# A change to a kernel

A Trainium2 kernel in Tile. Each change is traced through the code before it is run; then its result is given, and at the end why.

## The inputs

From the reference program:

~~~python
D_MODEL = 1024
BATCH = 1
SEQ = 128
DEPTH = 2
DEC_BATCH = 1
DEC_SEQ = 512
PAST_LEN = 128
GRID_W = 64
D_MIX = D_MODEL
MIX_W = D_MIX // 4
CHUNK = 128
EPS = 1e-6
SSD_HEAD_DIM = 64
SSD_HEADS = MIX_W // SSD_HEAD_DIM
SSD_GROUPS = 2
SSD_STATE = 64
SSD_CONV = 4
SSD_XBC = MIX_W + 2 * SSD_GROUPS * SSD_STATE
SSD_COLS = MIX_W + SSD_XBC + 2 * SSD_HEADS
RET_HEADS = 4
RET_HEAD_DIM = MIX_W // RET_HEADS
ROPE_BASE = 10000.0
RET_COLS = 4 * MIX_W
S5_GROUP_CH = 16
S5_GROUPS = MIX_W // S5_GROUP_CH
S5_STATE = 64
S5_COLS = MIX_W
LRU_BLOCKS = 4
LRU_BLOCK = MIX_W // LRU_BLOCKS
LRU_CONV = 4
LRU_C = 8.0
LRU_COLS = 2 * MIX_W
IN_COLS = SSD_COLS + RET_COLS + S5_COLS + LRU_COLS
D_FF = ((8 * D_MODEL // 3 + 127) // 128) * 128
FFN_CONV = 3
kernel_name = 'hybrid_diffusion_parallel_ssm_step'
_first_inputs = setup_inputs
_narrow_inputs = setup_inputs
~~~

The reference program's inputs, by name, type and shape:

~~~text
x_prompt: float32 [1, 128, 1024]
x_sample: float32 [1, 512, 1024]
state_ssd: float32 [1, 2, 2, 4, 64, 64]
state_ret: float32 [1, 2, 2, 4, 64, 64]
state_s5: float32 [1, 2, 2, 16, 64, 2]
state_lru: float32 [1, 2, 2, 256]
c: float32 [1, 1024]
c_ctx: float32 [1024]
norm1_w: float32 [2, 1024]
norm2_w: float32 [2, 1024]
mod_w: float32 [2, 1024, 6144]
mod_b: float32 [2, 6144]
w_in: float32 [2, 1024, 2568]
ssd_conv_w: float32 [2, 4, 512]
ssd_conv_b: float32 [2, 512]
ssd_dt_bias: float32 [2, 2, 4]
ssd_a_log: float32 [2, 2, 4]
ssd_d: float32 [2, 4]
ssd_norm_w: float32 [2, 256]
ret_gn_w: float32 [2, 256]
s5_lam_re: float32 [2, 2, 16, 64]
s5_lam_im: float32 [2, 2, 16, 64]
s5_log_step: float32 [2, 2, 16]
s5_b_re: float32 [2, 16, 64, 16]
s5_b_im: float32 [2, 16, 64, 16]
s5_c_re: float32 [2, 16, 16, 64]
s5_c_im: float32 [2, 16, 16, 64]
s5_d: float32 [2, 256]
s5_glu_w: float32 [2, 256, 512]
lru_conv_w: float32 [2, 4, 256]
lru_conv_b: float32 [2, 256]
lru_wa: float32 [2, 2, 4, 64, 64]
lru_ba: float32 [2, 2, 4, 64]
lru_wx: float32 [2, 2, 4, 64, 64]
lru_bx: float32 [2, 2, 4, 64]
lru_lambda: float32 [2, 2, 256]
w_out: float32 [2, 1024, 1024]
ffn_w_up: float32 [2, 1024, 5632]
ffn_conv_w: float32 [2, 3, 2816]
ffn_conv_b: float32 [2, 2816]
ffn_w_down: float32 [2, 2816, 1024]
final_norm_w: float32 [1024]
~~~

## The kernel

This version passes the check below. Parts that the changes do not touch are left out, as marked.

~~~python
from contextlib import ExitStack
import numpy as np
import concourse.bass as bass
import concourse.tile as tile
from concourse import mybir
from concourse._compat import with_exitstack
F32 = mybir.dt.float32
F32R = mybir.dt.float32r
I32 = mybir.dt.int32
AF = mybir.ActivationFunctionType
ALU = mybir.AluOpType
PSUM = bass.MemoryType.PSUM
DRAM = bass.MemoryType.DRAM
P = 128
NT = 640
PGW = 648
P0, S0 = 2, 133
EPS = 1e-6
L = 2
HALF = ((0, 320), (320, 320))
# ... lines 21 to 24 left out
TB = 161
RAWS, SPLITS = 4, 5
# ... lines 27 to 48 left out
def hybrid_kernel(ctx: ExitStack, tc: tile.TileContext, I, O, dbg=None):
    nc = tc.nc
    fresh, last = {}, {}
    sec = ["start"]
# ... lines 53 to 71 left out
    V, G, A, T, SP = Eng(nc.vector), Eng(nc.gpsimd), Eng(nc.scalar), Eng(nc.tensor), Eng(nc.sync)
# ... lines 73 to 77 left out
    smp = pool("sm")
# ... lines 79 to 83 left out
    def page(tag, dt=F32, name="pg"):
        t = pgp.tile([P, PGW], dt, tag=tag, name=name, bufs=PAGES[tag])
        fresh[t.tensor.name] = tag
        return t
    def paged(tag, shape, name, dt=F32):
        n = int(np.prod(shape))
        t = page(tag, dt, name)[:, :n]
        if len(shape) == 1:
            return t
        names = "abcd"[:len(shape)]
        return t.rearrange(f"p ({' '.join(names)}) -> p {' '.join(names)}", **dict(zip(names[1:], shape[1:])))
    def bank(tag):
        t = psp.tile([P, 512], F32, tag=tag, name=tag, bufs=BANKS[tag])
        fresh[t.tensor.name] = tag
        return t
    def r2f(ap):
        return ap.bitcast(F32)
    ct = cst.tile([P, NCST], F32, name="ct")
    SP.dma_start(ct, I["cst"])
    def C(name):
        o, w = CST[name]
        return ct[:, o:o + w]
# ... lines 106 to 116 left out
    idn = C("idn")
    def pr(l, name, i=0, n=None):
        o, w = PAR[name]
        return par[l][:, o + i:o + (w if n is None else i + n)]
# ... lines 121 to 128 left out
    def wsplit(ap, n, cut=512):
        out = []
        for c0 in range(0, n, cut):
            w = min(cut, n - c0)
            raw = wp.tile([P, 512], F32, tag="raw", name="raw", bufs=RAWS)
            SP.dma_start(raw[:, :w], ap[:, c0:c0 + w])
            hi = wp.tile([P, 512], F32R, tag="hi", name="hi", bufs=SPLITS)
            lo = wp.tile([P, 512], F32R, tag="lo", name="lo", bufs=SPLITS)
            A.copy(hi[:, :w], raw[:, :w])
            lo_i[0] += 1
            lo_eng[lo_i[0] % len(lo_eng)].tensor_tensor(lo[:, :w], raw[:, :w], r2f(hi[:, :w]), op=ALU.subtract)
            out.append((c0, c0 + w, hi, lo))
        return out
    def split(src, hi, lo, eng=None):
        A.copy(hi, src)
        (eng or G).tensor_tensor(lo, src, r2f(hi), op=ALU.subtract)
    def mm3(ps, wh, wl, mh, ml, first, last):
        T.matmul(ps, wh, mh, start=first, stop=False)
        T.matmul(ps, wh, ml, start=False, stop=False)
        T.matmul(ps, wl, mh, start=False, stop=last)
    def col_tile(w, act, nk=8, width=128, halves=(0, 1), col=None):
        col = col or (lambda k: k * width)
        old = sec[0]
        sec[0] = old + "*"
        out = [bank("mm") for _ in halves]
        for c0, c1, hi, lo in w:
            ks = [k for k in range(nk) if c0 <= col(k) < c1]
            for ps, h in zip(out, halves):
                o, n = HALF[h]
                for k in ks:
                    c = slice(col(k) - c0, col(k) - c0 + width)
                    mm3(ps[:width, :n], hi[:, c], lo[:, c], act[k][0][:, o:o + n], act[k][1][:, o:o + n],
                        k == 0, k == nk - 1)
        sec[0] = old
        return out
# ... lines 164 to 174 left out
    def mod_units(l, c):
        ps = bank("mod")
        for k in range(8):
            for i in range(2):
                raw = wp.tile([P, 512], F32, tag="raw", name="raw", bufs=RAWS)
# ... lines 180 to 187 left out
        tl = smp.tile([64, 16, 2], F32, tag="modtl", name="modtl")
        V.tensor_copy(tl, tt[64:128, :, 0:2])
        V.tensor_tensor(tl, tl, tt[0:64, :, 0:2], op=ALU.add)
        dst = modT[l][c]
        for j in range(2):
            src = tl[32 * j:32 * j + 32].rearrange("p (q b) c -> p q b c", b=4)
# ... lines 194 to 201 left out
    def filler(n=1):
        old = sec[0]
        sec[0] = "mod"
# ... lines 205 to 210 left out
        sec[0] = old
# ... lines 212 to 222 left out
        A.activation(q, ms, AF.Abs_reciprocal_sqrt, bias=c_eps)
        V.scalar_tensor_tensor(p, ms, EPS, q, op0=ALU.add, op1=ALU.mult)
        V.tensor_tensor(p, p, q, op=ALU.mult)
        V.scalar_tensor_tensor(out, p, -3.0, q, op0=ALU.add, op1=ALU.mult)
    class Norm:
# ... lines 228 to 230 left out
        def add(self, k, h):
# ... lines 232 to 236 left out
            sq = page("Y", name="nsq")[:, :n]
# ... lines 238 to 245 left out
        def apply(self, l, i, h, hh):
            am, sh = amul[l][i], modT[l][3 * i]
            o, n = HALF[h]
            for k in range(8):
                t = chp.tile([P, 320], F32, tag="nt", name="nt")
                hi, lo = [v[:, o:o + n] for v in hh[k]]
# ... lines 252 to 255 left out
                for a, w, c in CSEG[h]:
                    w = slice(a, a + w)
                    A.activation(hi[:, w], t[:, w], AF.Identity, bias=sh[:, k, c:c + 1])
                for a, w, c in CSEG[h]:
                    w = slice(a, a + w)
                    if k % 2:
                        A.activation(t[:, w], t[:, w], AF.Identity, bias=sh[:, k, c:c + 1])
                    else:
                        V.scalar_tensor_tensor(lo[:, w], t[:, w], sh[:, k, c:c + 1], r2f(hi[:, w]),
                                               op0=ALU.add, op1=ALU.subtract)
                if k % 2:
                    G.tensor_tensor(lo, t[:, :n], r2f(hi), op=ALU.subtract)
    def h_pages():
        return [(page("H", F32R, "hhi"), page("H", F32R, "hlo")) for _ in range(8)]
    def residual(m, h, ps, gate):
        o, n = HALF[h]
        for a, w, c in CSEG[h]:
            xs = x[m][:, o + a:o + a + w]
            V.scalar_tensor_tensor(xs, ps[:, a:a + w], gate[:, m, c:c + 1], xs, op0=ALU.mult, op1=ALU.add)
# ... lines 275 to 278 left out
    EVP = 400
    def evac(pss, pg, rows=P):
        with tc.high_priority(EVP):
            for h in range(2):
                o, n = HALF[h]
                A.copy(pg[:rows, o:o + n], pss[h][:rows, :n])
    def evac_padded(pss, pg):
        zero_pads(pg)
        with tc.high_priority(EVP):
# ... lines 288 to 299 stand in the diff
    cnt = [0]
    def sm(shape, dt=F32):
        cnt[0] += 1
        n = int(np.prod(shape))
        t = smp.tile([P, n], dt, tag=f"s16_{cnt[0] % 22}" if n <= 16 else f"s40_{cnt[0] % 12}", name="s")
        return t if len(shape) == 1 else t.rearrange("p (a b) -> p a b", b=shape[1])
    def s_tt(a, b, op, out=None):
        out = sm(a.shape[1:]) if out is None else out
        V.tensor_tensor(out, a, b, op=op)
# ... lines 309 to 318 left out
        V.scalar_tensor_tensor(out, a, s, b, op0=op0, op1=op1)
        return out
    M_, A_, S_ = ALU.mult, ALU.add, ALU.subtract
    MAGIC = 12582912.0
    def s_exp(xin, out=None):
        xc = s_ts(xin, 88.0, ALU.min, -87.0, ALU.max)
        k = s_ts(xc, 1.4426950408889634, M_, MAGIC, A_)
        s_ts(k, MAGIC, S_, out=k)
        r = s_stt(k, -0.693359375, xc, M_, A_, out=xc)
# ... lines 328 to 333 left out
        return s_tt(p, e.bitcast(F32), M_, out=out)
# ... lines 335 to 343 left out
        return s_ts(p, 2.0, M_, out=out)
# ... lines 345 to 349 left out
        return s_stt(y, 0.0, lg, ALU.max, A_, out=out)
    def s_sincos(th):
        k = s_ts(th, 0.6366197723675814, M_, MAGIC, A_)
        s_ts(k, MAGIC, S_, out=k)
# ... lines 354 to 364 left out
        cs = s_ts(p, 1.0, A_)
        f = s_ts(k, 0.25, M_, -0.375, A_)
        s_ts(f, MAGIC, A_, out=f)
        s_ts(f, MAGIC, S_, out=f)
# ... lines 369 to 385 left out
        s_tt(t1, t2, A_ if conj else S_, out=o[0])
# ... lines 387 to 392 left out
    for l in range(L):
        s5d.append((drm.tile([8, P, 512], F32, name=f"wb{l}"), drm.tile([8, P, 640], F32, name=f"wc{l}"),
# ... lines 395 to 398 left out
    def s5_prep(l):
        wb, wc, tb = s5d[l]
        def keep(name, shape):
            return smp.tile([P] + shape, F32, tag=f"k_{name}", name=name)
        step = keep("step", [16])
# ... lines 404 to 406 left out
        s_exp(s_tt(lre, step, M_), out=mag)
        cs, sn = s_sincos(s_tt(lim, step, M_))
# ... lines 409 to 420 left out
        s_tt(m2, m2, M_, out=s5m4[l])
# ... lines 422 to 430 left out
        s_tt(t1, rden, M_, out=cf[0])
        t1 = s_tt(s_tt(a[1][1], lre, M_), s_tt(nr, lim, M_), S_)
        s_tt(t1, rden, M_, out=cf[1])
        ap = (keep("apr", [16, 4]), keep("api", [16, 4]))
        cw = (keep("cwr", [16, 4]), keep("cwi", [16, 4]))
        for p in range(4):
            for d in range(2):
                j = 3 - p if d == 0 else p
                dst = [ap[i][:, 8 * d:8 * d + 8, j] for i in range(2)]
# ... lines 440 to 463 left out
        for d in range(2):
            for q in range(2):
# ... lines 466 to 482 left out
                for i in range(2):
                    V.tensor_copy(s5ph[l][:, i, o:o + 4], tab[i][:, :, 32])
                    dst = tb[4 * q:4 * q + 4, :, d, i, :].rearrange("q p c -> p q c")
# ... lines 486 to 491 left out
        for q in range(2):
# ... lines 493 to 501 left out
            ks = []
# ... lines 503 to 560 left out
            for i in range(4):
                for j in range(4):
                    dst = tt[32 * i:32 * i + 32, :, 32 * j:32 * j + 32]
# ... lines 564 to 572 left out
    def s5_mixer(l, hh, y):
# ... lines 574 to 578 left out
        tiles = first_tiles([I["w_in"][l, 4 + i] for i in range(2)], hh)
        for i in range(2):
# ... lines 581 to 587 left out
            for t0, n in ((0, 1), (1, 4)):
# ... lines 589 to 591 left out
                c0 = 33 * t0
# ... lines 593 to 596 left out
        def scans(g):
            q, pq = g // 4, g % 4
            u_ = uq[q][:, pq, :]
            wbt, tbt = page("B", name="wb"), page("B", name="tb")
            SP.dma_start(wbt[:, 0:512], wb[g])
            SP.dma_start(tbt[:, 0:644], tb[g].rearrange("p d i c -> p (d i c)"))
            tbv = tbt[:, 0:644].rearrange("p (d i c) -> p d i c", d=2, i=2)
            out = []
            for d in range(2):
                o = 8 * d + g
                ps = bank("b")
                mov = u_ if d == 0 else u_[:, ::-1]
                for i in range(2):
                    T.matmul(ps[:, TB * i:TB * i + TB], wbt[:, 256 * d + 128 * i:256 * d + 128 * i + 128], mov,
                             start=True, stop=True)
                pv = ps[:, 0:2 * TB].rearrange("p (i c) -> p i c", i=2)
                cb = tbv[:, d, 0:1, :].to_broadcast([P, 2, TB])
                sb = tbv[:, d, 1:2, :].to_broadcast([P, 2, TB])
                ta, rr = page("B", name="s5a"), page("B", name="s5r")
                tav = ta[:, 0:324].rearrange("p (i c) -> p i c", i=2)
                tb_ = ta[:, 324:646].rearrange("p (i c) -> p i c", i=2)
                s = 33 if d == 0 else 129
                V.tensor_tensor(tav[:, :, 1:162], pv, cb, op=M_)
                V.tensor_tensor(tb_, pv[:, ::-1, :], sb, op=M_)
                V.tensor_tensor(tav[:, 0, 1:162], tav[:, 0, 1:162], tb_[:, 0], op=A_)
                V.tensor_tensor(tav[:, 1, 1:162], tav[:, 1, 1:162], tb_[:, 1], op=S_)
                V.tensor_copy(tav[:, :, 0:s + 1:s], s5x0[l][:, :, o, :])
                rv = rr[:, 0:324].rearrange("p (i c) -> p i c", i=2)
                for i in range(2):
                    for a, b in ((0, s), (s, 162)):
                        V.tensor_tensor_scan(rv[:, i, a:b], s5m4[l][:, o:o + 1].to_broadcast([P, b - a]), tav[:, i, a:b],
                                             0.0, op0=M_, op1=A_)
                xa = rr[:, 324:646].rearrange("p (i c) -> p i c", i=2)
# ... lines 630 to 636 stand in the diff
            return out
        ytok = [None]
        def outs(g, xv):
            q, pq = g // 4, g % 4
            if pq == 0:
                ytok[0] = paged("B", [5, 128], "s5yt")
            yk = ytok[0]
            wct = page("B", name="wc")
            SP.dma_start(wct[:, 0:640], wc[g])
            ps = bank("b")
            T.matmul(ps[:, :TB], wct[:, 512:640], uq[q][:, pq, :], start=True, stop=False)
            for d in range(2):
                for i in range(2):
                    mov = xv[d][:, i, :] if d == 0 else xv[d][:, i, ::-1]
                    T.matmul(ps[:, :TB], wct[:, 256 * d + 128 * i:256 * d + 128 * i + 128], mov,
# ... lines 652 to 654 left out
            if pq == 3:
                yt.append(page("B", name="s5y"))
                for t0, n in ((0, 1), (1, 4)):
                    ps = bank("b")
                    for t in range(n):
                        T.transpose(ps[:, 128 * t:128 * t + 128], yk[:, t0 + t, :], idn)
                    A.copy(yt[q][:, 128 * t0:128 * (t0 + n)].rearrange("p (t c j) -> p t j c", j=4, c=32),
# ... lines 662 to 690 left out
    def lru_mixer(l, hh, y):
# ... lines 692 to 696 left out
        V.tensor_scalar(kk, kk, 2.0, None, op0=M_)
# ... lines 698 to 704 left out
        hs = []
        for i in range(2):
            yield
            pss = col_tile(wsplit(I["w_in"][l, i], 1024), hh)
            raw = page("A", name="lraw")
# ... lines 710 to 713 left out
            for d in range(2):
                o = 2 * d + i
                gt = []
                for ax in range(2):
                    t = page("A", name="lg")
                    for h in range(2):
                        ps = bank("a")
                        T.matmul(ps[:, 0:322], gw[d][:, ax, i, :], xr[:, 2 + 322 * h:324 + 322 * h], start=True, stop=True)
                        A.activation(t[:, 2 + 322 * h:324 + 322 * h], ps[:, 0:322], AF.Tanh, scale=0.5,
                                     bias=hb[:, 4 * ax + o:4 * ax + o + 1])
                    gt.append(t)
                tr, ti = gt[0][:, 2:2 + n], gt[1][:, 2:2 + n]
                th = page("A", name="lT")[:, 2:2 + n]
                A.activation(th, tr, AF.Tanh, scale=kk[:, o:o + 1], bias=kk[:, o:o + 1])
                A.activation(tr, tr, AF.Exp, scale=k2[:, o:o + 1], bias=k2[:, o:o + 1])
                A.activation(th, th, AF.Sqrt, scale=0.25)
# ... lines 730 to 734 left out
                hp = gt[1]
                ini = pr(l, "lri", o, 1)
                if d == 0:
                    G.tensor_copy(th[:, 130:131], ini)
                    V.tensor_tensor_scan(hp[:, 2:2 + n], tr, th, 0.0, op0=M_, op1=A_)
                    G.tensor_copy(st[:, d, i:i + 1], hp[:, 129:130])
                    h0 = hp
                else:
                    G.memset(tr[:, 643:644], 0.0)
                    G.tensor_copy(th[:, 643:644], ini)
                    V.tensor_tensor_scan(hp[:, 2:2 + n][:, ::-1], tr[:, ::-1], th[:, ::-1], 0.0, op0=M_, op1=A_)
                    G.tensor_copy(st[:, d, i:i + 1], hp[:, 2:3])
                    V.tensor_tensor(hp[:, 2:646], hp[:, 2:646], h0[:, 2:646], op=A_)
# ... lines 748 to 761 stand in the diff
        z = [paged(tag, [5, 128], name) for _ in range(2)]
# ... lines 763 to 807 stand in the diff
        na = s_exp(pr(l, "alog"))
        la = smp.tile([P, 5, 8], F32, tag="la", name="la")
        V.tensor_tensor(la, dt3, na.unsqueeze(1).to_broadcast([P, 5, 8]), op=M_)
        V.tensor_scalar(la, la, -1.0, None, op0=M_)
        ps = bank("c")
        T.matmul(ps[:, 0:40], C("triU"), la.rearrange("p a b -> p (a b)"), start=True, stop=True)
        T.matmul(ps[:, 40:80], C("triL"), la.rearrange("p a b -> p (a b)"), start=True, stop=True)
        T.matmul(ps[:, 80:120], C("ones"), la.rearrange("p a b -> p (a b)"), start=True, stop=True)
        cum = smp.tile([P, 5, 8], F32, tag="cum", name="cum")
        pv = ps[:, 0:120].rearrange("p (w a b) -> p w a b", w=3, b=8)
        V.tensor_copy(cum[:, :, 0:4], pv[:, 0, :, 0:4])
        V.tensor_copy(cum[:, :, 4:8], pv[:, 1, :, 4:8])
        tl = sm([5, 8])
        V.tensor_tensor(tl, pv[:, 2], cum, op=S_)
        A.activation(tl, tl, AF.Exp)
        tot = sm([5, 8])
        A.activation(tot, pv[:, 2], AF.Exp)
        cd = smp.tile([P, 5, 2, 2], F32, tag="scd", name="scd")
# ... lines 826 to 875 stand in the diff
                for d in range(2):
                    for g in range(2):
                        h = 4 * d + 2 * g + t
                        T.matmul(pf[:, 256 * d + 128 * g:256 * d + 128 * g + 128], la[:, k, h:h + 1].to_broadcast([P, 128]),
                                 C("triL" if d else "triU"), start=True, stop=True)
                ed = page("C", name="sE")
                e, dm = ed[:, 0:256], ed[:, 256:512]
                for g in range(2):
                    h = 2 * g + t
                    hs = slice(128 * g, 128 * g + 128)
# ... lines 886 to 921 stand in the diff
        nw = smp.tile([P, 2], F32, tag="snw", name="snw")
        V.tensor_scalar(nw, pr(l, "snw"), -0.5, None, op0=M_)
# ... lines 924 to 934 stand in the diff
            for t in range(2):
                yy = y[t][:, o:o + n]
                V.scalar_tensor_tensor(yy, yy, nw[:, t:t + 1], rs, op0=M_, op1=M_)
    def ret_mixer(l, hh, y):
        swap = [(i + 16) % 32 for i in range(32)]
        rtail = C("rtail").rearrange("p (d h) -> p d h", d=2)
# ... lines 941 to 1061 stand in the diff
            if l == 0 and i >= 1:
                filler(2)
        for n in gens:
            assert not step(n + str(l), gens[n])
        drain()
        if l == 0:
            mod_scale(0, 1)
        else:
            load_x(l)
        sec[0] = f"wout{l}"
        def parts(n):
            r = []
            for t in ys[n]:
                h, lo = page("H", F32R, "yhi"), page("H", F32R, "ylo")
                split(t[:, :NT], h[:, :NT], lo[:, :NT], V)
                r.append((h, lo))
            return r
        act = parts("lru") + parts("s5") + parts("ssd")
        for m in range(8):
            pss = col_tile(wsplit(I["w_o1"][l, m], 768, 384), act, nk=6)
            for h in range(2):
                residual(m, h, pss[h], modT[l][2])
        act = parts("ret")
        us = wsplit(I["w_o2"][l, 0], 1024) + wsplit(I["w_o2"][l, 1], 1024)
        norm = Norm()
        h2 = h_pages()
        for h in range(2):
            for m in range(8):
                pss = col_tile([(0, 512) + us[m // 2][2:]], act, nk=2, halves=(h,),
                               col=lambda k: (m % 2) * 256 + k * 128)
                residual(m, h, pss[0], modT[l][2])
# ... lines 1093 to 1098 left out
        for gi, gn in enumerate(GRP):
            aa = []
            sec[0] = f"up{l}"
            for k in range(gn):
                if f == 0:
                    gs = first_tiles([I["up"][l, 0], I["up"][l, 2]], h2)
                elif f > 1:
                    gs = [col_tile(wsplit(I["up"][l, 2 * f], 1024), h2)]
                filler()
# ... lines 1108 to 1114 stand in the diff
                a = page("Y", name="fa")
                for h in range(2):
                    o, n = HALF[h]
                    for b, w, s in SEG[h]:
                        V.tensor_tensor(a[:, o + b:o + b + w], c[:, s:s + w], pu[h][:, b:b + w], op=M_)
                ah, al = page("A", F32R, "fah"), page("A", F32R, "fal")
                split(a[:, :NT], ah[:, :NT], al[:, :NT], V)
                aa.append((ah, al))
                f += 1
            last = gi == len(GRP) - 1
            sec[0] = f"down{l}"
            ws = {}
            n2 = 4 if gn == 4 else 2
            for m, hs in [(m, (0, 1)) for m in range(8 - n2)] + [(m, (h,)) for h in range(2) for m in range(8 - n2, 8)]:
                if m not in ws:
                    ws[m] = wsplit(I["dn"][gi][l, m], gn * 128, 512 if gn == 4 else 384)
                pss = col_tile(ws[m], aa, nk=gn, halves=hs)
                for h, ps in zip(hs, pss):
# ... lines 1133 to 1136 left out
                if last and l + 1 < L and hs[-1] == 1:
                    SP.dma_start(xd[l + 1][m], x[m])
        sec[0] = "prep"
# ... lines 1140 to 1145 left out
    sec[0] = "init"
# ... lines 1147 to 1155 left out
    sec[0] = "prep"
# ... lines 1157 to 1159 left out
    sec[0] = "fin"
# ... lines 1161 to 1169 left out
def constants():
    c = np.zeros((P, NCST), np.float32)
    def put(name, v):
        o, w = CST[name]
        c[:, o:o + w] = np.asarray(v, np.float64).reshape(P, w)
# ... lines 1175 to 1179 left out
    blk = (i[:, None] // 64 == i[None, :] // 64) / 64.0
# ... lines 1181 to 1198 left out
    cd = np.zeros((P, 2, 2))
# ... lines 1200 to 1210 left out
    rot = np.zeros((2, P, 512), f32)
# ... lines 1212 to 1214 left out
        rot[0, p] = np.cos(ang.astype(np.float64))
        rot[1, p] = np.sin(ang.astype(np.float64)) * (-1.0 if d % 32 < 16 else 1.0)
    return c, rot
def layout(inp):
# ... lines 1219 to 1227 left out
    def cols(a):
        return np.swapaxes(a.reshape(a.shape[:-1] + (-1, P)), -1, -2)
    par = np.zeros((L, P, NPAR), np.float32)
    def put(name, v):
        o, w = PAR[name]
        par[:, :, o:o + w] = v.reshape(L, P, w)
# ... lines 1234 to 1275 left out
    rq, rk = tiles(r), tiles(r + 256)
# ... lines 1277 to 1323 left out
    yp, ys = y[:128][None], y[128:][None]
# ... lines 1325 to 1331 left out
    ssd = states(r["st_ssd"], lambda t, q: 2 * q + t)
    ret = states(r["st_ret"], lambda t, q: 2 * t + q)
    s5 = r["st_s5"].reshape(L, 2, 64, 2, 2, 8).transpose(0, 3, 5, 1, 2, 4).reshape(L, 2, 16, 64, 2)[None]
    lru = r["st_lru"].transpose(0, 2, 3, 1).reshape(L, 2, 256)[None]
    return tuple(np.ascontiguousarray(a) for a in (yp, ys, ssd, ret, s5, lru))
def kernel(**inputs):
# ... lines 1338 to 1340 left out
    arrays, I, O = {}, {}, {}
    for name, a in layout(inputs).items():
        arrays[f"in_{name}"] = a
        I[name] = nc.dram_tensor(f"in_{name}", a.shape, mybir.dt.from_np(a.dtype), kind="ExternalInput").ap()
    I["dn"] = [I.pop(f"dn{g}") for g in range(len(GRP))]
    for name, s in OUTS.items():
        O[name] = nc.dram_tensor(f"out_{name}", s, F32, kind="ExternalOutput").ap()
# ... lines 1348 to 1351 left out
~~~

## The check

Each version is built for the chip and then run in the instruction-level simulator with its race detector on. The run must end, and the outputs must be finite and agree with the reference within bounds. A version can fail by a data race, a semaphore race, a deadlock, NaN or inf, wrong values, a read of memory that it has not written, or a refusal by the build. The simulator fills memory that was never written with NaN and refuses most reads of bytes that still belong to an earlier tile. Tile gives a tile its slot at its first write; tiles of one tag take their slots in the order in which the code first writes them, while other ready work may be reordered; a deadlock over slots is found when the kernel is built.

## Change 1, to the kernel above

~~~diff
--- before.py
+++ after.py
@@ -288,12 +288,14 @@
             for h in range(2):
                 for a, w, d in SEG[h]:
                     A.copy(pg[:, d:d + w], pss[h][:, a:a + w])
-    def conv(src, dst, w, b, left, ntap):
+    def conv(src, dst, w, b, left, ntap, act=True):
         n = 643
         for i in range(ntap):
             s = src[:, 2 + i - left:2 + i - left + n]
             d = dst[:, 2:2 + n]
-            if i == 0:
+            if i == 0 and act:
+                A.activation(d, s, AF.Identity, scale=w[:, i:i + 1], bias=b)
+            elif i == 0:
                 V.tensor_scalar(d, s, w[:, i:i + 1], b, op0=ALU.mult, op1=ALU.add)
             else:
                 V.scalar_tensor_tensor(d, s, w[:, i:i + 1], d, op0=ALU.mult, op1=ALU.add)
@@ -630,7 +632,7 @@
                 V.tensor_tensor(xa, rv[:, :, 0:161], cb, op=M_)
                 G.tensor_tensor(tb_, rv[:, ::-1, 0:161], sb, op=M_)
                 V.tensor_tensor(xa[:, 0], xa[:, 0], tb_[:, 0], op=S_)
-                V.tensor_tensor(xa[:, 1], xa[:, 1], tb_[:, 1], op=A_)
+                G.tensor_tensor(xa[:, 1], xa[:, 1], tb_[:, 1], op=A_)
                 out.append(xa)
                 e = 32 if d == 0 else 161
                 G.tensor_copy(fin[:, d, :, g:g + 1], rv[:, :, e:e + 1])
@@ -748,14 +750,17 @@
             hs.append(hp)
         SP.dma_start(O["st_lru"][l], st)
         for i in range(2):
+            for a, w, s in ((0, 128, P0), (128, 512, S0)):
+                G.tensor_tensor(y[i][:, a:a + w], y[i][:, a:a + w], hs[i][:, s:s + w], op=M_)
+    def gates(l, hh, units, out, func):
+        for i in range(2):
             yield
-            pss = col_tile(wsplit(I["w_in"][l, 2 + i], 1024), hh)
+            pss = col_tile(wsplit(I["w_in"][l, units[i]], 1024), hh)
             for h in range(2):
                 o, w = HALF[h]
                 with tc.high_priority(EVP):
-                    A.activation(y[i][:, o:o + w], pss[h][:, :w], AF.Gelu_apprx_tanh)
-            for a, w, s in ((0, 128, P0), (128, 512, S0)):
-                G.tensor_tensor(y[i][:, a:a + w], y[i][:, a:a + w], hs[i][:, s:s + w], op=M_)
+                    A.activation(out[i][:, o:o + w], pss[h][:, :w], func)
+        yield
     def chunk_cols(k):
         return P0 if k == 0 else S0 + 128 * (k - 1)
     def halves_tile(tag, name):
@@ -763,45 +768,57 @@
         for g in range(2):
             G.memset(z[g][:, :, 64 - 64 * g:128 - 64 * g], 0.0)
         return z
+    def tokens(src, cols, tag, put):
+        for k0, n in ((0, 1), (1, 4)):
+            ps = bank(tag)
+            for k in range(n):
+                c = cols(k0 + k)
+                T.transpose(ps[:, 128 * k:128 * k + 128], src[:, c:c + 128], idn)
+            put(ps[:, 0:128 * n].rearrange("p (k c) -> p k c", c=128), k0, n)
     def enter_states(tag, btag, src, t, lhs, rhs, cd, out):
         S = [paged(tag, [4, 128], "S") for _ in range(2)]
         for d in range(2):
             G.memset(S[d], 0.0)
             SP.dma_start(S[d][:, 3 * d], src[:, d, t])
-        cs = paged(tag, [4, 2, 64], "cs")
-        for k in range(5):
+        for d in range(2):
             ps = bank(btag)
-            T.matmul(ps[:, 0:256], lhs(k), rhs(k), start=True, stop=True)
-            pv = ps[:, 0:256].rearrange("p (d g c) -> p d g c", d=2, g=2)
-            for g in range(2):
-                rows = slice(64 * g, 64 * g + 64)
-                A.copy(out[rows] if k == 0 else cs[rows, k - 1], pv[rows, :, g, :])
-        for j in range(3):
-            for d in range(2):
+            for j in range(4):
+                k = 0 if j == 0 else j if d == 0 else 5 - j
+                T.matmul(ps[:, 128 * j:128 * j + 128], lhs[:, k], rhs[d][:, k], start=True, stop=True)
+            blk = [slice(64 * g, 64 * g + 64) for g in range(2)]
+            for j in range(3):
                 ck = j if d == 0 else 3 - j
                 nx = ck + 1 if d == 0 else ck - 1
-                for g in range(2):
-                    rows, cols = slice(64 * g, 64 * g + 64), slice(64 * g, 64 * g + 64)
-                    V.scalar_tensor_tensor(S[d][rows, nx, cols], S[d][rows, ck, cols], cd(d, ck + 1)[rows],
-                                           cs[rows, ck, d, :], op0=M_, op1=A_)
+                for b in blk:
+                    V.scalar_tensor_tensor(S[d][b, nx, b], S[d][b, ck, b], cd(d, ck + 1)[b],
+                                           ps[b, 128 * (j + 1):128 * (j + 2)][:, b], op0=M_, op1=A_)
+            for b in blk:
+                A.copy(out[b, d], ps[b, b])
         return S
     def ssd_mixer(l, hh, y):
-        dr = smp.tile([P, 64], F32, tag="dtraw", name="dtraw")
-        SP.dma_start(dr, I["w_dt"][l])
-        dh = smp.tile([P, 64], F32R, tag="dthi", name="dthi")
-        dl = smp.tile([P, 64], F32R, tag="dtlo", name="dtlo")
-        V.tensor_copy(dh, dr)
-        V.tensor_tensor(dl, dr, r2f(dh), op=S_)
+        dr = smp.tile([P, 8, 8], F32, tag="dtraw", name="dtraw")
+        SP.dma_start(dr, I["w_dt"][l].rearrange("p (k c) -> p k c", c=8))
+        dw = smp.tile([P, 8, 16], F32R, tag="dtw", name="dtw")
+        V.tensor_copy(dw[:, :, 0:8], dr)
+        V.tensor_tensor(dw[:, :, 8:16], dr, r2f(dw[:, :, 0:8]), op=S_)
         yield
-        pss = col_tile([(0, 64, dh, dl)], hh, width=8)
         dtc = page("C", name="dtc")
-        evac(pss, dtc, rows=8)
+        old = sec[0]
+        sec[0] = old + "*"
+        for o, n in HALF:
+            ps = bank("mm")
+            for k in range(8):
+                for j in range(2):
+                    T.matmul(ps[:16, :n], dw[:, k], hh[k][j][:, o:o + n], start=k + j == 0, stop=k + j == 8)
+            A.copy(dtc[0:16, o:o + n], ps[:16, :n])
+        sec[0] = old
         ps = bank("c")
         for t in range(5):
-            T.transpose(ps[:, 8 * t:8 * t + 8], dtc[0:8, 128 * t:128 * t + 128], idn[0:8, 0:8])
+            T.transpose(ps[:, 16 * t:16 * t + 16], dtc[0:16, 128 * t:128 * t + 128], idn[0:16, 0:16])
         raw = sm([5, 8])
-        V.tensor_tensor(raw, ps[:, :40].rearrange("p (a b) -> p a b", b=8),
-                        pr(l, "dtb").unsqueeze(1).to_broadcast([P, 5, 8]), op=A_)
+        pv = ps[:, :80].rearrange("p (a b) -> p a b", b=16)
+        V.tensor_tensor(raw, pv[:, :, 0:8], pr(l, "dtb").unsqueeze(1).to_broadcast([P, 5, 8]), op=A_)
+        V.tensor_tensor(raw, raw, pv[:, :, 8:16], op=A_)
         dt = smp.tile([P, 40], F32, tag="dt", name="dt")
         s_softplus(raw.rearrange("p a b -> p (a b)"), out=dt)
         dt3 = dt.rearrange("p (a b) -> p a b", b=8)
@@ -826,50 +843,46 @@
         for g in range(2):
             V.tensor_copy(cd[64 * g:64 * g + 64],
                           tot[64 * g:64 * g + 64].rearrange("p a (d g t) -> p a d g t", d=2, g=2)[:, :, :, g, :])
-        tw = smp.tile([P, 5, 2, 2, 2], F32, tag="tw", name="tw")
-        tl5, dt5 = [v.rearrange("p a (d g t) -> p a d t g", d=2, t=2) for v in (tl, dt3)]
+        tw = smp.tile([P, 2, 2, 2, 5], F32, tag="tw", name="tw")
+        tl5, dt5 = [v.rearrange("p a (d g t) -> p d t g a", d=2, t=2) for v in (tl, dt3)]
         for d in range(2):
-            V.tensor_tensor(tw[:, :, d], tl5[:, :, d], dt5[:, :, d], op=M_)
+            V.tensor_tensor(tw[:, d], tl5[:, d], dt5[:, d], op=M_)
         def conv_tile(u, i):
             pss = col_tile(wsplit(I["w_in"][l, u], 1024), hh)
             rw = page("C", name="sraw")
             evac_padded(pss, rw)
             xc = page("C", name="sxc")
             conv(rw, xc, pr(l, "scw", 4 * i, 4), pr(l, "scb", i, 1), 2, 4)
+            A.activation(xc[:, 2:645], xc[:, 2:645], AF.Silu)
             return xc
         yield
         bt = conv_tile(6, 2)
-        A.activation(bt[:, 2:645], bt[:, 2:645], AF.Silu)
         yield
         cr = conv_tile(7, 3)
         cz = [page("C", name="cz") for _ in range(2)]
         for g in range(2):
             G.memset(cz[g][64 - 64 * g:128 - 64 * g, 2:645], 0.0)
-            A.activation(cz[g][64 * g:64 * g + 64, 2:645], cr[64 * g:64 * g + 64, 2:645], AF.Silu)
+            A.copy(cz[g][64 * g:64 * g + 64, 2:645], cr[64 * g:64 * g + 64, 2:645])
         btok = paged("C", [5, 128], "btok")
-        for k in range(5):
-            ps = bank("c")
-            T.transpose(ps[:, 0:128], bt[:, chunk_cols(k):chunk_cols(k) + 128], idn)
-            A.copy(btok[:, k], ps[:, 0:128])
+        tokens(bt, chunk_cols, "c", lambda ps, k0, n: A.copy(btok[:, k0:k0 + n], ps))
         so = smp.tile([P, 2, 2, 64], F32, tag="sso", name="sso")
         for t in range(2):
             yield
             xt = conv_tile(8 + 2 * t, t)
-            A.activation(xt[:, 2:645], xt[:, 2:645], AF.Silu)
             xz = halves_tile("C", "xz")
-            for k in range(5):
-                ps = bank("c")
-                T.transpose(ps[:, 0:128], xt[:, chunk_cols(k):chunk_cols(k) + 128], idn)
+            def put(ps, k0, n):
                 for g in range(2):
-                    A.copy(xz[g][:, k, 64 * g:64 * g + 64], ps[:, 64 * g:64 * g + 64])
-            def rhs(k):
-                xs = paged("C", [2, 2, 64], "sxs")
+                    w = slice(64 * g, 64 * g + 64)
+                    A.copy(xz[g][:, k0:k0 + n, w], ps[:, :, w])
+            tokens(xt, chunk_cols, "c", put)
+            xs = [paged("C", [5, 128], "sxs") for _ in range(2)]
+            for d in range(2):
                 for g in range(2):
-                    G.tensor_tensor(xs[:, :, g], xz[g][:, k, 64 * g:64 * g + 64].unsqueeze(1).to_broadcast([P, 2, 64]),
-                                    tw[:, k, :, t, g].unsqueeze(2).to_broadcast([P, 2, 64]), op=M_)
-                return xs.rearrange("p d g b -> p (d g b)")
-            S = enter_states("C", "c", I["st_ssd"][l], t, lambda k: btok[:, k], rhs,
-                             lambda d, k: cd[:, k, d, t:t + 1], so[:, :, t])
+                    w = slice(64 * g, 64 * g + 64)
+                    G.tensor_tensor(xs[d][:, :, w], xz[g][:, :, w], tw[:, d, t, g].unsqueeze(2).to_broadcast([P, 5, 64]),
+                                    op=M_)
+            S = enter_states("C", "c", I["st_ssd"][l], t, btok, xs, lambda d, k: cd[:, k, d, t:t + 1], so[:, :, t])
+            gtag = "a" if t else "c"
             for k in range(5):
                 c0 = chunk_cols(k)
                 pf = bank("c")
@@ -886,36 +899,29 @@
                     V.tensor_scalar(e[:, hs], pf[:, hs], cum[:, k, h:h + 1], None, op0=S_)
                     V.scalar_tensor_tensor(e[:, hs], pf[:, 256 + 128 * g:384 + 128 * g], cum[:, k, 4 + h:5 + h], e[:, hs],
                                            op0=S_, op1=ALU.min)
-                    G.tensor_scalar(dm[:, hs], C("triL"), dt3[:, k, 4 + h:5 + h], None, op0=M_)
+                    A.activation(dm[:, hs], C("triL"), AF.Copy, scale=dt3[:, k, 4 + h:5 + h])
                     V.scalar_tensor_tensor(dm[:, hs], C("triU"), dt3[:, k, h:h + 1], dm[:, hs], op0=M_, op1=A_)
                 A.activation(e, e, AF.Exp)
-                mc = page("C", name="sM")
-                m, ce = mc[:, 0:256], mc[:, 256:512].rearrange("p (d c) -> p d c", d=2)
                 if k:
+                    if k % 2:
+                        ces = paged("C", [2, 2, 128], "sM")
+                    ce = ces[:, k % 2]
                     for g in range(2):
                         rows = slice(64 * g, 64 * g + 64)
                         A.activation(ce[rows], pf[rows].rearrange("p (d g c) -> p d g c", d=2, g=2)[:, :, g, :], AF.Exp)
-                        V.tensor_tensor(ce[rows], ce[rows],
-                                        cz[g][rows, c0:c0 + 128].unsqueeze(1).to_broadcast([64, 2, 128]), op=M_)
+                    V.tensor_tensor(ce, ce, cr[:, c0:c0 + 128].unsqueeze(1).to_broadcast([P, 2, 128]), op=M_)
                 G.tensor_tensor(e, e, dm, op=M_)
-                ps = bank("c")
+                ps = bank(gtag)
                 for g in range(2):
                     T.matmul(ps[:, 128 * g:128 * g + 128], bt[:, c0:c0 + 128], cz[g][:, c0:c0 + 128], start=True, stop=True)
-                V.tensor_tensor(m, e, ps[:, :256], op=M_)
-                ps = bank("c")
-                out = ps[:, 0:128]
+                V.tensor_tensor(dm, e, ps[:, :256], op=M_)
+                out = ps[:, 256:384]
                 for g in range(2):
-                    T.matmul(out, xz[g][:, k], m[:, 128 * g:128 * g + 128], start=g == 0, stop=g == 1 and k == 0)
+                    T.matmul(out, xz[g][:, k], dm[:, 128 * g:128 * g + 128], start=g == 0, stop=g == 1 and k == 0)
                 if k:
                     for d in range(2):
                         T.matmul(out, S[d][:, k - 1], ce[:, d], start=False, stop=d == 1)
                 V.scalar_tensor_tensor(xt[:, c0:c0 + 128], xt[:, c0:c0 + 128], pr(l, "sd", t, 1), out, op0=M_, op1=A_)
-            yield
-            pss = col_tile(wsplit(I["w_in"][l, 9 + 2 * t], 1024), hh)
-            for h in range(2):
-                o, n = HALF[h]
-                with tc.high_priority(EVP):
-                    A.activation(y[t][:, o:o + n], pss[h][:, :n], AF.Silu)
             for a, w, s in ((0, 128, P0), (128, 512, S0)):
                 V.tensor_tensor(y[t][:, a:a + w], y[t][:, a:a + w], xt[:, s:s + w], op=M_)
         SP.dma_start(O["st_ssd"][l], so)
@@ -924,11 +930,11 @@
         sq = [page("C", name="ssq") for _ in range(2)]
         for t in range(2):
             A.activation(sq[t][:, :NT], y[t][:, :NT], AF.Square, scale=1.0 / 16.0)
-        G.tensor_tensor(sq[0][:, :NT], sq[0][:, :NT], sq[1][:, :NT], op=A_)
         for h in range(2):
             o, n = HALF[h]
             ps = bank("c")
-            T.matmul(ps[:, :n], C("ones"), sq[0][:, o:o + n], start=True, stop=True)
+            for t in range(2):
+                T.matmul(ps[:, :n], C("ones"), sq[t][:, o:o + n], start=t == 0, stop=t == 1)
             rs = sq[1][:, o:o + n]
             p = chp.tile([P, 320], F32, tag="nt", name="srs")
             rsqrt_of(ps[:, :n], sq[0][:, o:o + n], p[:, :n], rs)
@@ -941,121 +947,141 @@
         rcd = C("rcd").rearrange("p (d t) -> p d t", d=2)
         rrow = C("rrow").rearrange("p (d t c) -> p d t c", d=2, t=2)
         so = smp.tile([P, 2, 2, 64], F32, tag="rso", name="rso")
-        vz = None
-        for t in range(2):
-            cosp, sinp = page("A", name="rcos"), page("A", name="rsin")
-            SP.dma_start(cosp[:, :512], I["rot"][0])
-            SP.dma_start(sinp[:, :512], I["rot"][1])
-            qk = []
-            for i in range(2):
-                yield
-                pss = col_tile(wsplit(I["w_in"][l, 12 + (0 if t == 0 else 4) + i], 1024), hh)
-                q = page("A", name="rq")
-                evac(pss, q)
-                sw = page("A", name="rsw")
-                V.stream_shuffle(sw[:, :512], q[:, 128:640], swap)
-                V.tensor_tensor(sw[:, :512], sw[:, :512], sinp[:, :512], op=M_)
-                G.tensor_tensor(q[:, 128:640], q[:, 128:640], cosp[:, :512], op=M_)
-                V.tensor_tensor(q[:, 128:640], q[:, 128:640], sw[:, :512], op=A_)
-                qk.append(q)
-            q, kx = qk
-            if t == 0:
-                yield
-                units = wsplit(I["w_in"][l, 14], 1024) + wsplit(I["w_in"][l, 15], 1024)
-                vz = [halves_tile("A", "vz") for _ in range(2)]
-                for c in range(5):
-                    ps = bank("a")
-                    for k in range(8):
-                        hi, lo = units[k // 2][2:]
-                        w = slice((k % 2) * 256, (k % 2) * 256 + 256)
-                        mh, ml = [v[:, 128 * c:128 * c + 128] for v in hh[k]]
-                        T.matmul(ps[:, :256], mh, hi[:, w], start=k == 0, stop=False)
-                        T.matmul(ps[:, :256], mh, lo[:, w], start=False, stop=False)
-                        T.matmul(ps[:, :256], ml, hi[:, w], start=False, stop=k == 7)
-                    for i in range(2):
-                        for g in range(2):
-                            w = slice(64 * g, 64 * g + 64)
-                            A.copy(vz[i][g][:, c, w], ps[:, 128 * i + 64 * g:128 * i + 64 * g + 64])
+        cosp, sinp = page("A", name="rcos"), page("A", name="rsin")
+        SP.dma_start(cosp[:, :512], I["rot"][0])
+        SP.dma_start(sinp[:, :512], I["rot"][1])
+        def rotated(u):
+            pss = col_tile(wsplit(I["w_in"][l, u], 1024), hh)
+            q = page("A", name="rq")
+            evac(pss, q)
+            sw = page("A", name="rsw")
+            V.stream_shuffle(sw[:, :512], q[:, 128:640], swap)
+            V.tensor_tensor(sw[:, :512], sw[:, :512], sinp[:, :512], op=M_)
+            G.tensor_tensor(q[:, 128:640], q[:, 128:640], cosp[:, :512], op=M_)
+            V.tensor_tensor(q[:, 128:640], q[:, 128:640], sw[:, :512], op=A_)
+            return q
+        def attend(t, q, kx):
             ktok = paged("A", [5, 128], "ktok")
-            for k in range(5):
-                ps = bank("a")
-                T.transpose(ps[:, 0:128], kx[:, 128 * k:128 * k + 128], idn)
-                A.copy(ktok[:, k], ps[:, 0:128])
-            def rhs(k):
-                vs = paged("A", [2, 2, 64], "rvs")
+            tokens(kx, lambda k: 128 * k, "b", lambda ps, k0, n: A.copy(ktok[:, k0:k0 + n], ps))
+            vs = [paged("A", [5, 128], "rvs") for _ in range(2)]
+            for d in range(2):
                 for g in range(2):
-                    G.tensor_tensor(vs[:, :, g], vz[t][g][:, k, 64 * g:64 * g + 64].unsqueeze(1).to_broadcast([P, 2, 64]),
-                                    rtail[:, :, 2 * t + g].unsqueeze(2).to_broadcast([P, 2, 64]), op=M_)
-                return vs.rearrange("p d g b -> p (d g b)")
-            S = enter_states("A", "a", I["st_ret"][l], t, lambda k: ktok[:, k], rhs,
-                             lambda d, k: rcd[:, d, t:t + 1], so[:, :, t])
+                    w = slice(64 * g, 64 * g + 64)
+                    A.activation(vs[d][:, :, w], vz[t][g][:, :, w], AF.Copy, scale=rtail[:, d, 2 * t + g:2 * t + g + 1])
+            S = enter_states("A", "b", I["st_ret"][l], t, ktok, vs, lambda d, k: rcd[:, d, t:t + 1], so[:, :, t])
             qz = []
             for g in range(2):
                 q_ = page("A", name="qz")
                 G.memset(q_[64 - 64 * g:128 - 64 * g, 0:NT], 0.0)
                 A.copy(q_[64 * g:64 * g + 64, 0:NT], q[64 * g:64 * g + 64, 0:NT])
                 qz.append(q_)
-            for k in range(5):
-                cs = slice(128 * k, 128 * k + 128)
-                ps = bank("a")
+            qe = [paged("A", [4, 128], "qe") for _ in range(2)]
+            for d in range(2):
+                G.tensor_tensor(qe[d], q[:, 128:640].rearrange("p (k c) -> p k c", c=128),
+                                rrow[:, d, t, :].unsqueeze(1).to_broadcast([P, 4, 128]), op=M_)
+            ms = {}
+            for ks in ((0, 1), (2, 3), (4,)):
+                ps = bank("b")
+                m = paged("A", [2, 256], "rM")
+                for j, k in enumerate(ks):
+                    cs = slice(128 * k, 128 * k + 128)
+                    for g in range(2):
+                        o = 256 * j + 128 * g
+                        T.matmul(ps[:, o:o + 128], kx[:, cs], qz[g][:, cs], start=True, stop=True)
+                    ms[k] = m[:, j]
+                n = len(ks)
+                V.tensor_tensor(m[:, 0:n], ps[:, 0:256 * n].rearrange("p (k c) -> p k c", c=256),
+                                C("rdec")[:, 256 * t:256 * t + 256].unsqueeze(1).to_broadcast([P, n, 256]), op=M_)
+            for k0, n in ((0, 1), (1, 4)):
+                ps = bank("b")
+                for k in range(k0, k0 + n):
+                    out = ps[:, 128 * (k - k0):128 * (k - k0) + 128]
+                    for g in range(2):
+                        T.matmul(out, vz[t][g][:, k], ms[k][:, 128 * g:128 * g + 128], start=g == 0,
+                                 stop=g == 1 and k == 0)
+                    if k:
+                        for d in range(2):
+                            T.matmul(out, S[d][:, k - 1], qe[d][:, k - 1], start=False, stop=d == 1)
+                A.copy(y[t][:, 128 * k0:128 * (k0 + n)], ps[:, 0:128 * n])
+        yield
+        q = rotated(12)
+        yield
+        kx = rotated(13)
+        yield
+        units = wsplit(I["w_in"][l, 14], 1024) + wsplit(I["w_in"][l, 15], 1024)
+        vz = [halves_tile("B", "vz") for _ in range(2)]
+        for c0 in (0, 2, 4):
+            n = min(2, 5 - c0)
+            ps = bank("b")
+            old = sec[0]
+            sec[0] = old + "*"
+            for c in range(n):
+                for k in range(8):
+                    hi, lo = units[k // 2][2:]
+                    w = slice((k % 2) * 256, (k % 2) * 256 + 256)
+                    mh, ml = [v[:, 128 * (c0 + c):128 * (c0 + c) + 128] for v in hh[k]]
+                    o = ps[:, 256 * c:256 * c + 256]
+                    T.matmul(o, mh, hi[:, w], start=k == 0, stop=False)
+                    T.matmul(o, mh, lo[:, w], start=False, stop=False)
+                    T.matmul(o, ml, hi[:, w], start=False, stop=k == 7)
+            sec[0] = old
+            for i in range(2):
                 for g in range(2):
-                    T.matmul(ps[:, 128 * g:128 * g + 128], kx[:, cs], qz[g][:, cs], start=True, stop=True)
-                mq = page("A", name="rM")
-                m, qe = mq[:, 0:256], mq[:, 256:512].rearrange("p (d c) -> p d c", d=2)
-                V.tensor_tensor(m, ps[:, 0:256], C("rdec")[:, 256 * t:256 * t + 256], op=M_)
-                ps = bank("a")
-                out = ps[:, 0:128]
-                for g in range(2):
-                    T.matmul(out, vz[t][g][:, k], m[:, 128 * g:128 * g + 128], start=g == 0, stop=g == 1 and k == 0)
-                if k:
-                    for d in range(2):
-                        G.tensor_tensor(qe[:, d], q[:, cs], rrow[:, d, t, :], op=M_)
-                        T.matmul(out, S[d][:, k - 1], qe[:, d], start=False, stop=d == 1)
-                A.copy(y[t][:, cs], out)
+                    w = 128 * i + 64 * g
+                    A.copy(vz[i][g][:, c0:c0 + n, 64 * g:64 * g + 64],
+                           ps[:, 0:256 * n].rearrange("p (c w) -> p c w", w=256)[:, :, w:w + 64])
+        attend(0, q, kx)
+        yield
+        q = rotated(16)
+        yield
+        kx = rotated(17)
+        gg = [page("A", name="rg") for _ in range(2)]
+        gt = gates(l, hh, (18, 19), gg, AF.Silu)
+        next(gt)
+        for _ in range(2):
+            yield
+            next(gt)
+        attend(1, q, kx)
         SP.dma_start(O["st_ret"][l], so)
         nw = smp.tile([P, 2], F32, tag="rnw", name="rnw")
         V.tensor_scalar(nw, pr(l, "gnw"), -0.5, None, op0=M_)
         for t in range(2):
-            gg = page("A", name="rg")
-            yield
-            pss = col_tile(wsplit(I["w_in"][l, 18 + t], 1024), hh)
-            for h in range(2):
-                o, n = HALF[h]
-                with tc.high_priority(EVP):
-                    A.activation(gg[:, o:o + n], pss[h][:, :n], AF.Silu)
             sq = page("A", name="rsq")
             for h in range(2):
                 o, n = HALF[h]
-                ps = bank("a")
+                ps = bank("b")
                 T.matmul(ps[:, :n], C("cen"), y[t][:, o:o + n], start=True, stop=True)
                 A.copy(y[t][:, o:o + n], ps[:, :n])
                 A.activation(sq[:, o:o + n], ps[:, :n], AF.Square)
-                ps = bank("a")
+                ps = bank("b")
                 T.matmul(ps[:, :n], C("j64"), sq[:, o:o + n], start=True, stop=True)
                 rs = chp.tile([P, 320], F32, tag="nt", name="rrs")
                 p = chp.tile([P, 320], F32, tag="nt", name="rrp")
                 rsqrt_of(ps[:, :n], sq[:, o:o + n], p, rs)
                 V.scalar_tensor_tensor(rs, rs, nw[:, t:t + 1], y[t][:, o:o + n], op0=M_, op1=M_)
-                V.tensor_tensor(y[t][:, o:o + n], rs, gg[:, o:o + n], op=M_)
+                V.tensor_tensor(y[t][:, o:o + n], rs, gg[t][:, o:o + n], op=M_)
     def step(name, g):
         old = sec[0]
         sec[0] = name
         more = next(g, 0) is None
         sec[0] = old
         return more
-    ORDER = ["s5", "ssd", "ssd", "lru", "ssd", "ssd", "lru", "ssd", "lru", "lru", "ssd", "ssd",
-             "ret", "ret", "ret", "ret", "ret", "ret", "ret"]
+    ORDER = "s5 ssd lru ssd lru gb ssd ssd gb z ssd z ret ret ret ret ret ret ret".split()
     def layer(l, norm):
         sec[0] = f"norm{l}"
         hh = h_pages()
         for h in range(2):
             norm.apply(l, 0, h, hh)
-        ys, gens = {}, {}
-        for n, f in (("s5", s5_mixer), ("lru", lru_mixer), ("ssd", ssd_mixer), ("ret", ret_mixer)):
-            ys[n] = [page("Y", name="y" + n) for _ in range(2)]
-            gens[n] = f(l, hh, ys[n])
-            step(n + str(l), gens[n])
+        ys = {n: [page("Y", name="y" + n) for _ in range(2)] for n in ("s5", "lru", "ssd", "ret")}
+        gens = {"s5": s5_mixer(l, hh, ys["s5"]), "lru": lru_mixer(l, hh, ys["lru"]), "ssd": ssd_mixer(l, hh, ys["ssd"]),
+                "ret": ret_mixer(l, hh, ys["ret"]), "gb": gates(l, hh, (2, 3), ys["lru"], AF.Gelu_apprx_tanh),
+                "z": gates(l, hh, (9, 11), ys["ssd"], AF.Silu)}
+        for n in gens:
+            if n != "ret":
+                step(n + str(l), gens[n])
         for i, n in enumerate(ORDER):
+            if n == "ret" and "ret" not in ORDER[:i]:
+                step(n + str(l), gens[n])
             step(n + str(l), gens[n])
             if i == 0 and l == 0:
                 load_x(0)
@@ -1108,7 +1134,7 @@
                 raw = page("Y", name="fraw")
                 evac_padded(gs.pop(0), raw)
                 c = page("Y", name="fc")
-                conv(raw, c, pr(l, "fcw", 3 * f, 3), pr(l, "fcb", f, 1), 1, 3)
+                conv(raw, c, pr(l, "fcw", 3 * f, 3), pr(l, "fcb", f, 1), 1, 3, False)
                 A.activation(c[:, 2:645], c[:, 2:645], AF.Silu)
                 pu = col_tile(wsplit(I["up"][l, 2 * f + 1], 1024), h2)
                 filler()
~~~

### Trace

1. The diff, hunk by hunk.
 - `conv` gains `act`. Tap 0 goes to ScalarE by default.
 - `scans`: the `xa[:, 1]` add moves to GpSimd.
 - `lru_mixer` drops its two gate yields and keeps the product into `y`. A new generator `gates` writes `out[i]` and has three yields.
 - `tokens` packs up to four transposes in one bank. `enter_states` uses one bank per direction with four 128-column blocks.
 - `ssd_mixer` dt path: `dw` is [128, 8, 16] F32R, with 16 output rows. `tw` is reordered to (d, t, g, a).
 - `ssd_mixer` body: `xs` is batched, `ces` spans two chunks, `dm` is reused for the product, `out` is columns 256:384, and the unit 9/11 gates are removed.
 - The ssd norm sums squares in PSUM.
 - `ret_mixer` is restructured into `rotated` and `attend`, with banks "b" and `vz` in tag B.
 - `ORDER`, `layer` and `gens` are rewritten with "gb" and "z". The feed-forward `conv` passes `False`.

2. `conv`: `A.activation(d, s, AF.Identity, scale=w[:, i:i + 1], bias=b)`. Is this legal and equal to the old line? The Trainium skill's ScalarE page gives func(scale·in + bias) with [P,1] pointer operands, which matches `s*w+b`. For ssd, left is 2, so tap 0 reads columns 0:643 and tap 3 reads 3:646, inside the 648-column page. Later taps accumulate into the same `d`. Closed.

3. `scans`: `G.tensor_tensor(xa[:, 1], xa[:, 1], tb_[:, 1], op=A_)` has only SBUF operands, since `xa` is in `rr` and `tb_` in `ta`. Its sources are written by `V.tensor_tensor(xa, ...)` and the GpSimd multiply, both tracked tile accesses.

4. `enter_states` indices. For d=0, j = 0..3 gives k = 0, 1, 2, 3. For d=1 it gives k = 0, 4, 3, 2. In the recurrence with d=1, j=0: ck = 3, nx = 2, block 1 holds k = 4 = ck+1. At j=2: ck = 1, nx = 0, block 3 holds k = 2 = ck+1. For d=0, j=2: ck = 2, block 3 holds k = 3. Each matches the old `cs[rows, ck]`. Chunk 0 goes to `out[b, d]` from `ps[b, b]`, [64, 64] on both sides. All four matmuls are complete single groups on disjoint columns, so clearing the bits loses nothing. The bank is full at 512 columns.

5. dt path. `start=k + j == 0` holds only at (0,0). `stop=k + j == 8` holds only at (7,1). The sixteen products are (dh, dl) against (hi, lo). Rows 0:8 carry dh and rows 8:16 carry dl. Transposes place 16 columns per tile, 80 in all. `raw` adds both halves, each VectorE instruction taking one PSUM input. The result keeps the old three products and adds the small dl·lo term. Correct.

6. `tw` and `xs`. `tw[:, d, t, g]` is [P, 5], broadcast to [P, 5, 64], matching `xz[g][:, :, w]`. `xs[d]` columns 64g..64g+63 match the diagonal blocks of step 4. Both g halves are written before the matmul reads.

7. The chunk loop. `ces` is created at k = 1 and k = 3. k = 1 uses index 1, k = 2 index 0, k = 3 index 1, k = 4 index 0. Both row halves of `ce` are written before the full-partition multiply with `cr`, which is now Silu'd inside `conv_tile`. `dm` (256 columns) is read by GpSimd into `e` before VectorE overwrites it. `out` opens a group in columns 256:384 after the two score groups are complete, and the Trainium skill's PSUM page says `first_mm` clears bits and not data, so scores remain readable. No fault.

8. The in-place product needs a written `y`. Who writes it, and when? In `ssd_mixer` the reader is `V.tensor_tensor(y[t][:, a:a + w], y[t][:, a:a + w], xt[:, s:s + w], op=M_)`. The old writer in the same iteration, `A.activation(y[t][:, o:o + n], pss[h][:, :n], AF.Silu)`, is deleted. The new writer is generator "z", `A.activation(out[i][:, o:o + w], pss[h][:, :w], func)`, so the order of steps decides.

9. `ORDER` by index: 0 s5, 1 ssd, 2 lru, 3 ssd, 4 lru, 5 gb, 6 ssd, 7 ssd, 8 gb, 9 z, 10 ssd, 11 z, then seven ret. Priming runs each generator except ret to its first `yield`. `gates` has `yield` as the first statement of its loop, so priming "z" and "gb" writes nothing.
 ssd's yields stand before dt, bt, cr, t=0 and t=1.
 - Index 1 runs dt.
 - Index 3 runs bt.
 - Index 6 runs cr and `btok`.
 - Index 7 runs the whole t=0 body, including the product into `y[0]`.
 - Index 9 is the first z step that writes `y[0]`.
 - Index 10 runs t=1, the product into `y[1]`, the squares and the norm.
 - Index 11 writes `y[1]`.
 So both products are traced before their gate exists.

10. Could something else have filled `y`? `ys = {n: [page("Y", name="y" + n) ...` only names pages, and no line initialises them. Could a hidden yield shift ssd? Its yields all stand in printed lines. The old count agrees: seven yields, seven "ssd" entries. The new one has five and five. Dependencies are recorded in traced order, so the later z write becomes a write after the product, never its source.

11. The same question for lru. Its printed yields are two, one per `i`, and the old four entries fitted the old four yields. Index 2 runs i=0. Index 4 runs i=1, the state DMA, and `G.tensor_tensor(y[i][:, a:a + w], y[i][:, a:a + w], hs[i][:, s:s + w], op=M_)` for both i. "gb" first writes at index 5. Some lru lines are left out, but the printed ones place this read before its writer too. On them it is the earliest bad read.

12. What does the read meet? The product is the first access and first write of the `ylru` tile, so the slot is taken there and its input bytes are either NaN fill or an earlier Y page, for instance `nsq` from the norm. The simulator refuses the latter. NaN fill is likewise memory never written. If the run went on, the gates would overwrite `y` and the products would be lost.

13. Remaining places. ret: seven yields and seven entries plus a prime, and inside it `next(gt)` primes then writes both `gg` pages before they are used, so the local use of `gates` is right. `vz` groups at columns 0 and 256 run one after the other. `ms[k]` pairs (0,1), (2,3), (4) fit 512 columns. The ssd norm's `start=t == 0, stop=t == 1` sums both tiles. The asserts hold for gb and z: their fourth `next` ends them.

14. Weighing. The unwritten `y` reads at indices 4, 7 and 10 follow from trace order and occur on every schedule. NaN on the way or wrong values would only be later consequences. The forecast is a stop on a read of memory that its tile never wrote.

Verdict before the run: it reads memory that it has not written, or goes out of bounds (chance of passing: 4 in 100).

### Result

The version read memory that it had not written, or went out of bounds.

~~~text
RuntimeError: Attempt to read data for sbuf tensor ylru_1322 (id: 363) accessed memory that's potentially conflicting with
  - nsq_176 (line 85, id: 55)
~~~

## Trying a fix

Steps 9, 11 and 12 found it: `ylru_1322` (id 363) is read by the lru product before "gb" writes it, on bytes of `nsq_176` (id 55, line 85). A repair by `ORDER` alone must place both gb steps before the second lru, and each z before its ssd body, as step 9 requires.

~~~diff
--- before.py
+++ after.py
@@ -1067,5 +1067,5 @@
         sec[0] = old
         return more
-    ORDER = "s5 ssd lru ssd lru gb ssd ssd gb z ssd z ret ret ret ret ret ret ret".split()
+    ORDER = "s5 ssd lru gb ssd gb lru ssd z ssd z ssd ret ret ret ret ret ret ret".split()
     def layer(l, norm):
         sec[0] = f"norm{l}"
~~~

The gb entries at 3 and 5 write both lru gates before the lru product at 6; z at 8 and 10 write `y[0]` and `y[1]` before the ssd bodies at 9 and 11. Counts stay at nineteen, and lru and ssd steps keep their relative order, so their A and C pages are claimed as before. Only Y slots are taken in a different order, and their number is not printed. Wrong values that the first stop hid remain the main risk; passing is likely. Chance of passing: 85 in 100.

The patched version passed the check.

The run confirms that the patched order removes the stop and that the whole change meets the bounds; the patched version was not run on a chip. The patch cures the fault and keeps both `gates` generators, changing only seven of the nineteen entries of `ORDER`. "Only Y slots are taken in a different order" is false: by the printed lines the `ylru` and `yssd` pages keep their order from the failing version, while the gates' `mm`, `raw`, `hi` and `lo` tiles move.

## Why change 1 failed

The rule about an earlier tile's bytes comes from the stated check and the message. For its input, an in-place product depends only on writes traced before it. The old kernel was protected because each gate activation stood just before its product in the same generator.

By the code, a chip would be harmed (not run): the product uses stale bytes, and the later Gelu activation overwrites it, so the factor `hs` is lost from `y`.

The trace in hindsight. The forecast of the failing run was right. Steps 9 and 11 decided it, and step 12 had named the possible earlier owner. The recounts hold: five ssd yields against five entries, seven for ret, and three yields in `gates`. Step 11 rested partly on left-out lru lines, and the results bear out its reading. The failing run stopped before it could show the ssd fault of steps 8 to 10; the patched version does not have it, because "z" now precedes each ssd product. The values behind the closures in steps 2 to 7 and 13 are not tested by the failing run; the passing run tests them only together, so no single hunk is proven by it.

To carry over. When a producer moves out of a generator into a separately stepped one, number the yields, count the priming step, and check against the order list that each write whose value a read needs is traced before that read.
